# A change to a kernel

A Trainium2 kernel in Tile. Each change is traced through the code before it is run; then its result is given, and at the end why.

## The inputs

From the reference program:

~~~python
D_MODEL = 1024
BATCH = 1
SEQ = 1024
DEPTH = 1
CHUNK = 64
CONV_CH = D_MODEL // 2
CONV_WIDTH = 31
RET_HEADS = 8
RET_DV = (D_MODEL // 2) // RET_HEADS
RET_DK = RET_DV // 2
D_MIX = CONV_CH + RET_HEADS * RET_DV
N_MEM = 256
XATTN_HEADS = 4
XATTN_HEAD_DIM = D_MODEL // XATTN_HEADS
D_FF = 4 * D_MODEL
ROPE_BASE = 10000.0
EPS = 1e-6
IN_SPLITS = (CONV_CH, CONV_CH, RET_HEADS * RET_DK, RET_HEADS * RET_DK, RET_HEADS * RET_DV, RET_HEADS * RET_DV)
D_IN = sum(IN_SPLITS)
GRID_W = 64
CTX_LEN = 256
N_HEADS = 8
N_KV_HEADS = 2
HEAD_DIM = 64
GQA_GROUP = N_HEADS // N_KV_HEADS
ATT_WIDTH = N_HEADS * HEAD_DIM
KV_WIDTH = N_KV_HEADS * HEAD_DIM
CONV_WIDTH_2 = D_MODEL - ATT_WIDTH
CONV_GROUPS = 8
CONV_K = 3
WINDOW = 128
BLOCK = 128
ROPE_THETA = 10000.0
N_EXPERTS = 16
EC_CAPACITY_FACTOR = 2
D_EXPERT = 1024
IN_WIDTH = ATT_WIDTH + 2 * KV_WIDTH + 3 * CONV_WIDTH_2
_drawn_inputs = setup_inputs
def setup_inputs(seed=0):
    out = dict(first_inputs(seed))
    for name, value in second_inputs(seed + 1).items():
        if name != "x":
            out[name + "_2"] = value
    return out
def setup_inputs(seed=0):
    import zlib
    import numpy as np
    out = dict(_drawn_inputs(seed))
    spreads = {}
    factors = {'norm_mix_w': 2.868,
     'conv_b': 3.204,
     'conv_ln_w': 5.297,
     'conv_ln_b': 6.616,
     'ret_gn_w': 6.232,
     'norm_xattn_w': 8.0,
     'norm_mem_w': 8.0,
     'norm_mlp_w': 3.073,
     'ctx_2': 3.867,
     'b_ada_2': 4.615,
     'sink_2': 8.0,
     'g_ffn_2': 3.066}
    for name, (base, spread) in spreads.items():
        noise = np.random.default_rng([zlib.crc32(name.encode()), seed]).standard_normal(out[name].shape)
        drawn = base * np.exp(spread * noise) if base else spread * noise
        out[name] = __import__('jax').numpy.asarray(drawn.astype(out[name].dtype))
    for name, factor in factors.items():
        out[name] = (out[name] * factor).astype(out[name].dtype)
    return out
~~~

## The kernel

This version passes the check below. Parts that the changes do not touch are left out, as marked.

~~~python
import math
from contextlib import ExitStack
import numpy as np
import concourse.bass as bass
import concourse.tile as tile
from concourse import mybir
from concourse._compat import with_exitstack
F32 = mybir.dt.float32
F32R = mybir.dt.float32r
BF = mybir.dt.bfloat16
I32 = mybir.dt.int32
U32 = mybir.dt.uint32
AF = mybir.ActivationFunctionType
OP = mybir.AluOpType
AX = mybir.AxisListType
EPS = 1e-6
MLP_CHUNKS = [2, 2] + [4] * 7
D = 1024
S = 1024
HALF = 512
NEG = -1.0e30
INV_FREQ = [1.0, 0.5623413324356079, 0.3162277638912201, 0.17782793939113617,
# ... lines 23 to 27 left out
def tile_kernel(ctx: ExitStack, tc: tile.TileContext, d, out, stop=None, dbg=None):
    nc = tc.nc
    pe, act, dve, pool = nc.tensor, nc.scalar, nc.vector, nc.gpsimd
    cst = ctx.enter_context(tc.tile_pool(name="cst", bufs=1))
    sb = ctx.enter_context(tc.tile_pool(name="sb", bufs=1))
    psum = ExitStack()
    ps = [psum.enter_context(tc.tile_pool(name="psA", bufs=1, space=bass.MemoryType.PSUM))]
    def new_psum(name):
        psum.close()
        ps[0] = psum.enter_context(tc.tile_pool(name=name, bufs=1, space=bass.MemoryType.PSUM))
    ctx.callback(psum.close)
    dr = ctx.enter_context(tc.tile_pool(name="dr", bufs=1, space=bass.MemoryType.DRAM))
    cnt = [0]
    def nm(s):
        cnt[0] += 1
        return f"{s}_{cnt[0]}"
    def R(i, shape, dt=F32, name="r"):
        return sb.tile(shape, dt, tag=f"R{i}", bufs=1, name=nm(name))
    def T(i, shape, dt=F32, name="t"):
        return sb.tile(shape, dt, tag=f"T{i}", bufs=1, name=nm(name))
    def B(i, name="b"):
        return ps[0].tile([128, 512], F32, tag=f"B{i}", bufs=1, name=nm(name))
    class Ring:
        def __init__(self, items):
            self.items, self.n = list(items), 0
        def __call__(self):
            self.n += 1
            return self.items[(self.n - 1) % len(self.items)]
    tn = {}
    def tiny(shape, role=None, ring=32):
        n = tn.get(role, 0)
        tn[role] = n + 1
        return sb.tile(shape, F32, tag=f"y{role or ''}{n % ring}", bufs=1, name=nm("y"))
    ident = cst.tile([128, 128], F32, name="ident")
    with tc.high_priority(offset=4500):
        nc.sync.dma_start(ident, d["ident"])
    small = cst.tile([128, 216], F32, name="small")
    with tc.high_priority(offset=4000):
        nc.sync.dma_start(small, d["small"])
    kc = cst.tile([128, 40], F32, name="kc")
# ... lines 68 to 79 left out
    def bcast(t, src, n):
        nc.sync.dma_start(t, bass.AP(tensor=src.tensor, offset=src.offset, ap=[[0, 128], [1, n]]))
        return t
    def bc(i, src, n=1024):
        return bcast(R(i, [128, n], name="bc"), src, n)
    def split(hi, lo, src):
        act.activation(hi, src, AF.Copy)
        dve.tensor_sub(lo, src, hi.bitcast(F32))
    raw_ring = [Ring([("raw", i) for i in range(3)])]
    w_ring = [Ring(range(5))]
    def raw_unit(src):
        pre, i = raw_ring[0]()
        raw = sb.tile([128, 1024], F32, tag=f"{pre}{i}", bufs=1, name=nm("raw"))
        nc.sync.dma_start(raw, src)
        return raw
    def wunits(src, i0, n, ahead=1500):
        res = []
        with tc.high_priority(offset=ahead):
            for u in range(i0, i0 + n):
                raw = raw_unit(src[u])
                w = sb.tile([128, 2, 1024], F32R, tag=f"W{w_ring[0]()}", bufs=1, name=nm("w"))
                split(w[:, 0, :], w[:, 1, :], raw)
                res.append(w)
        return res
    def mm3(out_, l, r, first, last):
        pe.matmul(out_, l[0], r[0], start=first, stop=False)
        pe.matmul(out_, l[0], r[1], start=False, stop=False)
        pe.matmul(out_, l[1], r[0], start=False, stop=last)
    def tm_part(p, lhs, units, k0, first, last):
        n = 2 * len(units)
        for k in range(n):
            w = units[k // 2]
            o = (k % 2) * 512
            mm3(p, lhs(k0 + k), (w[:, 0, o:o + 512], w[:, 1, o:o + 512]), first and k == 0, last and k == n - 1)
    def tm_block(p, lhs, units):
        tm_part(p, lhs, units, 0, True, True)
    def fm_block(p, unit, rhs, n=512):
        for k in range(8):
            mm3(p[:, :n], (unit[:, 0, k * 128:(k + 1) * 128], unit[:, 1, k * 128:(k + 1) * 128]),
                rhs(k), k == 0, k == 7)
    def rsqrt_of(ss, scale, n=1, eps=EPS):
        v = tiny([128, n])
        dve.tensor_scalar(v, ss, scale, eps, op0=OP.mult, op1=OP.add)
        s = tiny([128, n])
        act.activation(s, v, AF.Sqrt)
        r = tiny([128, n])
        dve.reciprocal(r, s)
        a = tiny([128, n])
        dve.tensor_mul(a, r, r)
        dve.tensor_mul(a, a, v)
        dve.tensor_scalar(a, a, -0.5, 1.5, op0=OP.mult, op1=OP.add)
        r2 = tiny([128, n])
        dve.tensor_mul(r2, r, a)
        return r2
    junk = cst.tile([128, 1024], BF, name="junk")
    def sumsq(x):
        ss = tiny([128, 1])
        act.activation(junk, x, AF.Square, accum_out=ss)
        return ss
    def row_rstd(x):
        return rsqrt_of(sumsq(x), 1.0 / D)
    def unit_rows(x):
        dve.tensor_scalar(x, x, row_rstd(x), None, op0=OP.mult)
        return x
    def scaled(dst, x, r, gain):
        dve.scalar_tensor_tensor(dst, x, r, gain, op0=OP.mult, op1=OP.mult)
        return dst
    tmod = Ring([4, 5, 7])
    def evac_split(hi, lo, p, gain=None, shift=None):
        if gain is None:
            act.activation(hi, p, AF.Copy)
            dve.tensor_sub(lo, p, hi.bitcast(F32))
        elif shift is None:
            act.activation(hi, p, AF.Copy, scale=gain)
            dve.scalar_tensor_tensor(lo, p, gain, hi.bitcast(F32), op0=OP.mult, op1=OP.subtract)
        else:
            n = p.shape[-1]
            f = T(tmod(), [128, n], name="mod")
            act.activation(f, p, AF.Identity, scale=gain, bias=shift)
            dve.tensor_copy(hi, f)
            dve.tensor_sub(lo, f, hi.bitcast(F32))
    def col(c, k):
        return None if c is None else c[:, k:k + 1]
    def to_fm(xs, regs, banks, name="hT", gain=None, shift=None):
        res = []
        for k, reg in enumerate(regs):
            p = B(banks(), "ptT")
            for j, x in enumerate(xs):
                pe.transpose(p[:, j * 128:(j + 1) * 128], x[:, k * 128:(k + 1) * 128], ident)
            h = R(reg, [128, 2, 512], F32R, name=name)
            evac_split(h[:, 0, :], h[:, 1, :], p, col(gain, k), col(shift, k))
            res.append(h)
        return res
    def fm_pairs(xs, regs, banks, gain, shift=None):
        res = []
        for kp in range(4):
            p = B(banks(), "ptP")
            for kk in range(2):
                for j, x in enumerate(xs):
                    o = kk * 256 + j * 128
                    k = 2 * kp + kk
                    pe.transpose(p[:, o:o + 128], x[:, k * 128:(k + 1) * 128], ident)
            h = R(regs[kp], [128, 2, 2, 256], F32R, name="hP")
            p3 = p.rearrange("p (k n) -> p k n", k=2)
            for kk in range(2):
                k = 2 * kp + kk
                evac_split(h[:, kk, 0, :], h[:, kk, 1, :], p3[:, kk, :], col(gain, k), col(shift, k))
            res.append(h)
        return res
    def pair_rhs(hP, sl):
        def f(k):
            h = hP[k // 2]
            return (h[:, k % 2, 0, sl], h[:, k % 2, 1, sl])
        return f
    def fm_one(x, regs, banks, parts=(0, 1), res=None, gain=None, shift=None):
        res = {} if res is None else res
        for kp in parts:
            p = B(banks(), "pt1")
            for kk in range(4):
                k = 4 * kp + kk
                pe.transpose(p[:, kk * 128:(kk + 1) * 128], x[:, k * 128:(k + 1) * 128], ident)
            h = R(regs[kp], [128, 2, 512], F32R, name="x1T")
            if gain is None:
                evac_split(h[:, 0, :], h[:, 1, :], p)
            else:
                f = T(tmod(), [128, 512], name="mod")
                for kk in range(4):
                    k, cs_ = 4 * kp + kk, rows(kk)
                    act.activation(f[:, cs_], p[:, cs_], AF.Identity, scale=col(gain, k), bias=col(shift, k))
                dve.tensor_copy(h[:, 0, :], f)
                dve.tensor_sub(h[:, 1, :], f, h[:, 0, :].bitcast(F32))
            res[kp] = h
        def f(k):
            h = res[k // 4]
            o = (k % 4) * 128
            return (h[:, 0, o:o + 128], h[:, 1, o:o + 128])
        return f, res
    def tile_of(hT, t):
        half, j = divmod(t, 4)
        def f(k):
            h = hT[half][k]
            return (h[:, 0, j * 128:(j + 1) * 128], h[:, 1, j * 128:(j + 1) * 128])
        return f
    def half_of(hT, half):
        def f(k):
            h = hT[half][k]
            return (h[:, 0, :], h[:, 1, :])
        return f
    def rows(t, n=1):
        return slice(t * 128, (t + n) * 128)
    def dbg_store(name, ap, src):
        if dbg is not None and name in dbg:
            nc.gpsimd.dma_start(dbg[name][ap], src)
    def load(t, src):
        nc.sync.dma_start(t, src)
        return t
    def store(dst, t):
        nc.sync.dma_start(dst, t)
    def dram(shape, name, dt=F32):
        return dr.tile(shape, dt, name=name)
    H = {0: list(range(0, 8)), 1: list(range(8, 16))}
# ... lines 241 to 244 left out
    for half in range(2):
        with tc.high_priority(offset=4000 if half == 0 else 0):
            xs = [load(R([17, 18, 19, 20, 24, 25, 26, 27][half * 4 + j], [128, 1024], name="x"), x_d[rows(half * 4 + j), :])
                  for j in range(4)]
            hT[half] = to_fm([unit_rows(x) for x in xs], H[half], pt, gain=g_in)
    xs = [unit_rows(load(R(28 + j, [128, 1024], name="mem"), d["mem"][rows(j), :])) for j in range(2)]
    memT = fm_pairs(xs, [16, 22, 23, 32], pt, g_mem)
    pos_i = cst.tile([128, 8], I32, name="pos_i")
    load(pos_i, d["positions"])
    posf = cst.tile([128, 8], F32, name="posf")
# ... lines 255 to 259 left out
    TWO_PI = 2 * math.pi
# ... lines 261 to 263 left out
    MAGIC = 12582912.0
    def turns(k, a, unit):
        dve.tensor_scalar(k, a, 1.0 / (TWO_PI * unit), MAGIC, op0=OP.mult, op1=OP.add)
        dve.tensor_scalar(k, k, MAGIC, unit, op0=OP.subtract, op1=OP.mult)
    def less(a, k, c):
        dve.scalar_tensor_tensor(a, k, -c, a, op0=OP.mult, op1=OP.add)
# ... lines 270 to 290 left out
    for c in range(4):
        ua, ub = wunits(d["w_in_fm"], 2 * c, 2)
        for half in range(2):
            sl = slice(half * HALF, (half + 1) * HALF)
            p = B(pm(), "cb")
            fm_block(p, ub, half_of(hT, half))
# ... lines 297 to 301 left out
            dve.tensor_mul(uh, p, sg)
            store(u_d[c][:, sl], uh)
    with tc.high_priority(offset=-3000):
        for c in range(4):
# ... lines 306 to 308 left out
            for s in range(1, 31):
                dve.scalar_tensor_tensor(yc[:, s:], uc[:, :1024 - s], convw[:, c, 30 - s:31 - s], yc[:, s:],
                                         op0=OP.mult, op1=OP.add)
            store(y_d[c], yc)
    qr_d = [dram([128, 2, 512], f"qr_{t}") for t in range(8)]
    v_d = [dram([128, 512], f"v_{t}") for t in range(8)]
    yr_d = [dram([128, 512], f"yr_{t}") for t in range(8)]
    uni = wunits(d["w_in_tm"], 4, 4)
    for t in range(8):
        p = B(pm(), "qk")
# ... lines 319 to 322 left out
        A = T(4 + 2 * (t % 2), [128, 512], name="rotA")
# ... lines 324 to 328 left out
        A = A.rearrange("p (g h f) -> p g h f", g=16, h=2)
        Bt = Bt.rearrange("p (g h f) -> p g h f", g=16, h=2)
        dve.tensor_sub(dst[:, :, 0, :], A[:, :, 0, :], Bt[:, :, 1, :])
        dve.tensor_add(dst[:, :, 1, :], Bt[:, :, 0, :], A[:, :, 1, :])
        store(qr_d[t][:, 0, :], r2)
    uni = wunits(d["w_in_tm"], 8, 4)
    pv_ring = Ring([0, 1])
    uv = uni
    def v_tile(t):
        p = B(pv_ring(), "v")
        tm_block(p, tile_of(hT, t), uv)
        r2 = T(tr2(), [128, 512], name="vt")
        act.activation(r2, p, AF.Copy)
        store(v_d[t], r2)
    M = load(R(21, [128, 8, 128], name="M"), d["decay"].rearrange("p (h i) -> p h i", h=8))
    St = T(7, [128, 512], name="St")
# ... lines 345 to 347 left out
    def retention(t):
# ... lines 349 to 358 left out
        qkT = qkTs[0][:, t % 2, :]
        act.activation(qkT, p, AF.Copy)
        for hh in range(4):
            hs = slice(32 * hh, 32 * hh + 32)
            act.activation(qbd[hs, :, hh, :], p[hs, 0:256].rearrange("p (b i) -> p b i", b=2), AF.Copy)
        PT = []
        for b in range(2):
# ... lines 366 to 371 left out
        for b in range(2):
            p = B(3 + b, "yin")
            for q in range(2):
                ps_ = slice(q * 256, (q + 1) * 256)
                pe.matmul(p[:, ps_], vt[:, rows(2 * b + q)], PT[b][:, ps_], start=True, stop=True)
            pv = p.rearrange("p (q h i) -> p q h i", q=2, h=2)
            for r in range(2):
                act.activation(yF[64 * r:64 * r + 64, 2 * b:2 * b + 2, :], pv[64 * r:64 * r + 64, :, r, :], AF.Copy)
        p = B(2, "yT")
        for q in range(4):
# ... lines 382 to 384 left out
        if t > 0:
            px = B(5, "yx")
            for b in range(2):
                ss = slice(b * 256, (b + 1) * 256)
                pe.matmul(px[:, ss], qkT[:, rows(b)], St[:, ss], start=True, stop=True)
            yx = T(6, [128, 8, 64], name="yx")
            dve.tensor_mul(yx, px.rearrange("p (h e) -> p h e", h=8), xi[:, :, None].to_broadcast([128, 8, 64]))
# ... lines 392 to 394 left out
        if t < 7:
# ... lines 396 to 400 left out
            for b in range(2):
                vs = slice(b * 256, (b + 1) * 256)
                pe.matmul(p[:, vs], kzf[:, rows(b)], vt[:, vs], start=True, stop=True)
            p4 = p.rearrange("p (b h e) -> p b h e", b=2, h=4)
            for hh in range(4):
                hs = slice(32 * hh, 32 * hh + 32)
                act.activation(kvm[hs, :, hh, :], p4[hs, :, hh, :], AF.Copy)
            if t == 0:
                dve.tensor_copy(St, kvm.rearrange("p b h e -> p (b h e)"))
            else:
                for b in range(2):
                    vs = slice(b * 256, (b + 1) * 256)
                    dve.scalar_tensor_tensor(St[:, vs], St[:, vs], g128[:, b:b + 1], kvm[:, b].rearrange("p h e -> p (h e)"),
                                             op0=OP.mult, op1=OP.add)
        st = tiny([128, 8, 6], "bst", 1)
        with tc.high_priority(offset=200):
            mv = tiny([128, 8, 2], "bmv", 2)
            for h in range(8):
                dve.bn_stats(st[:, h, :], yt[:, h, :])
            for h in range(8):
                dve.bn_aggr(mv[:, h, :], st[:, h, :])
            r = rsqrt_of(mv[:, :, 1], 1.0, n=8)
            for h in range(8):
                dve.tensor_scalar(yt[:, h, :], yt[:, h, :], mv[:, h, 0:1], r[:, h:h + 1], op0=OP.subtract, op1=OP.mult)
            ytf = yt.rearrange("p h e -> p (h e)")
            dve.tensor_mul(ytf, rg, ytf)
        store(yr_d[t], ytf)
    for t in range(8):
        v_tile(t)
    ug = wunits(d["w_in_tm"], 0, 4)
    def rg_tile(t):
        p = B(pv_ring(), "rg")
        tm_block(p, tile_of(hT, t), ug)
        r2 = T(tr2(), [128, 512], name="rg")
        act.activation(r2, p, AF.Silu)
        store(qr_d[t][:, 1, :], r2)
    for t in range(4):
        rg_tile(t)
# ... lines 439 to 443 left out
    H = {0: [0, 1, 2, 3, 8, 9, 10, 11], 1: [4, 5, 6, 7, 12, 13, 14, 15]}
    ptl = Ring([6, 7])
    zr = Ring([0, 1, 2, 3])
    def merged_ret(half):
        yr = [R(17 + 2 * half + i, [128, 2, 512], name="yr") for i in range(2)]
        for j in range(4):
            load(yr[j // 2][:, j % 2, :], yr_d[half * 4 + j])
        return to_fm([yr[j // 2][:, j % 2, :] for j in range(4)], H[half][:4], ptl, name="mT", gain=g_ret)
    def merged_conv(half):
        hs = slice(half * HALF, (half + 1) * HALF)
        yh = [R(17 + i, [128, 2, 512], name="yh") for i in range(2)]
        for c in range(4):
            load(yh[c // 2][:, c % 2, :], y_d[c][:, hs])
        zs = []
        for j in range(4):
            p = B(ptl(), "yc")
            for c in range(4):
                pe.transpose(p[:, c * 128:(c + 1) * 128], yh[c // 2][:, c % 2, rows(j)], ident)
            st = tiny([128, 6])
            mv = tiny([128, 2])
            dve.bn_stats(st, p)
            dve.bn_aggr(mv, st)
            r = rsqrt_of(mv[:, 1:2], 1.0)
            z = R(zr(), [128, 512], name="z")
            dve.tensor_scalar(z, p, mv[:, 0:1], r, op0=OP.subtract, op1=OP.mult)
            zs.append(z)
        con = []
        for c in range(4):
# ... lines 472 to 474 left out
            f = R(19 + c % 2, [128, 512], name="zsl")
            act.activation(f, p, AF.Silu, scale=col(ln_w, c), bias=col(ln_b, c))
            m = R(H[half][4 + c], [128, 2, 512], F32R, name="mT")
            split(m[:, 0, :], m[:, 1, :], f)
            con.append(m)
        return con
# ... lines 481 to 484 left out
    for h in range(4):
        uni = wunits(d["xk_fm"], 2 * h, 2)
        p = B(pmem(), "km")
        for b in range(2):
            fm_block(p[:, b * 256:(b + 1) * 256], uni[b], pair_rhs(memT, slice(0, 256)), n=256)
        kt = R(24 + h, [128, 2, 512], F32R, name="Kt")
        evac_split(kt[:, 0, :], kt[:, 1, :], p)
        Kt.append(kt)
    for nb in range(2):
        uni = wunits(d["xv_tm"], 4 * nb, 4)
        for j in range(2):
            p = B(pmem(), "vm")
# ... lines 497 to 503 left out
    def add_out(src, units_src, act_T, tiles, dst_d, name, hxr):
        for nb in range(2):
            uni = wunits(units_src, 4 * nb, 4)
            cs = slice(nb * 512, (nb + 1) * 512)
            for t in tiles:
                x = load(hxr(), src[rows(t), cs])
                p = B(pm(), "wo")
                tm_block(p, tile_of(act_T, t), uni)
                dve.tensor_add(x, p, x)
                store(dst_d[rows(t), cs], x)
                dbg_store(name, (rows(t), cs), x)
    def hx_place():
        return T(hxT(), [128, 512], name="hx")
    def normed(src, half, g, regs, hregs, name):
        xs = []
        for j in range(4):
            x = load(R(regs[j], [128, 1024], name="hin"), src[rows(half * 4 + j), :])
            xs.append(unit_rows(x))
        return to_fm(xs, hregs, pt, name=name, gain=g)
    h1_d = dram([1024, 1024], "h1_d")
    h2_d = dram([1024, 1024], "h2_d")
    HIN = [17, 18, 19, 20]
# ... lines 526 to 530 left out
    def xattn(half):
        oT = []
        for h in range(4):
            uni = wunits(d["xq_fm"], 2 * h, 2)
            qT = []
            for b in range(2):
# ... lines 537 to 542 left out
            for jp in range(2):
                p = B(pt(), "sc")
                for jj in range(2):
                    js = rows(2 * jp + jj)
                    for b in range(2):
                        ks = slice(b * 256, (b + 1) * 256)
                        mm3(p[:, jj * 256:(jj + 1) * 256], (qT[b][:, 0, js], qT[b][:, 1, js]),
                            (Kt[h][:, 0, ks], Kt[h][:, 1, ks]), b == 0, b == 1)
                mx = tiny([128, 2])
                p3 = p.rearrange("p (j m) -> p j m", j=2)
                dve.tensor_reduce(mx, p3, axis=AX.X, op=OP.max)
                nmx = tiny([128, 2])
                dve.tensor_scalar(nmx, mx, -1.0 / 16, None, op0=OP.mult)
                P = T(Pring(), [128, 2, 256], name="P")
                sm = tiny([128, 2])
                for jj in range(2):
                    act.activation(P[:, jj, :], p3[:, jj, :], AF.Exp, bias=nmx[:, jj:jj + 1], scale=1.0 / 16,
                                   accum_out=sm[:, jj:jj + 1])
                rs = tiny([128, 2])
                dve.reciprocal(rs, sm)
                for jj in range(2):
                    dve.tensor_scalar(P[:, jj, :], P[:, jj, :], rs[:, jj:jj + 1], None, op0=OP.mult)
                    Ps.append(P[:, jj, :])
            PT = []
# ... lines 567 to 594 left out
    ones = cst.tile([128, 1], F32, name="ones")
    dve.memset(ones, 1.0)
    cs = cst.tile([128, 16], F32, name="cs")
    act.activation(cs, cvec, AF.Silu)
    def mod_group(g):
        r0, sl = g // 2, slice((g % 2) * 512, (g % 2) * 512 + 512)
        srcs = [(0, r0)] + ([(8, 6 + r0)] if r0 < 2 else [])
        accs = [T(4 + i, [128, 512], name="macc") for i in range(len(srcs))]
# ... lines 603 to 613 left out
        for (_, r), a in zip(srcs, accs):
# ... lines 615 to 617 left out
            dve.tensor_add(row, p[:1, :], ba)
            store(mod_d[r:r + 1, sl], row)
    rr = Ring([0, 1])
    rv = Ring([2, 3])
    UT = {0: [16, 21, 22, 23], 1: [17, 18, 19, 20]}
    ch0 = 0
    for ch, fbs in enumerate(MLP_CHUNKS):
        uT = {0: [], 1: []}
        for fb in range(fbs):
            uni = wunits(d["up_fm"], ch0 + fb, 1)
            for half in range(2):
                p = B(pm(), "up")
# ... lines 630 to 632 left out
                v = T(rv(), [128, 512], name="sq")
                act.activation(v, r, AF.Square)
                ut = R(UT[half][fb], [128, 2, 512], F32R, name="uT")
                dve.tensor_copy(ut[:, 0, :], v)
# ... lines 637 to 644 left out
        for nb, t in order:
            if nb not in uni:
                uni[nb] = wunits(d["down_tm"], ch0 + nb * nu, nu)
            sl = slice(nb * 512, (nb + 1) * 512)
            p = B(pm(), "dn")
            tm_block(p, tile_of(uT, t), uni[nb])
            dve.tensor_add(acc[t][:, sl], p, acc[t][:, sl])
        ch0 += fbs
        if 1 <= ch < 7:
            mod_group(2 * ch - 2)
            mod_group(2 * ch - 1)
    def row_bc(i, r):
        return bc(i, mod_d[r:r + 1, :])
    def gain_of(i, src, r, tmp):
        a = row_bc(i, r)
        g = bc(tmp, src)
        dve.scalar_tensor_tensor(a, a, 1.0, g, op0=OP.add, op1=OP.mult)
        return a
    wf = bc(32, d["norm_f_w"])
    modc = cst.tile([128, 4, 8], F32, name="modc")
# ... lines 665 to 671 left out
    Z = [4, 5, 6, 7, 16, 17, 18, 19]
    zs = []
    for t in range(8):
        x = acc[t]
        dbg_store("h3", (rows(t), slice(0, 1024)), x)
        s1 = sumsq(x)
        dve.tensor_mul(x, x, wf)
        s2 = sumsq(x)
        r = rsqrt_of(s1, 1.0 / D)
        q2 = tiny([128, 1])
        dve.tensor_mul(q2, r, r)
        dve.tensor_mul(q2, q2, s2)
        r2 = rsqrt_of(q2, 1.0 / D)
        r3 = tiny([128, 1])
        dve.tensor_mul(r3, r, r2)
        z = R(Z[t], [128, 1024], name="z")
        dve.tensor_scalar(z, x, r3, None, op0=OP.mult)
        act.activation(x, x, AF.Copy, scale=r)
        store(x2_d[rows(t), :], x)
        zs.append(z)
    cx = [unit_rows(load(R(12 + j, [128, 1024], name="ctx"), d["ctx"][rows(j), :])) for j in range(2)]
    hT2[0] = to_fm(zs[:4], H[0], pt, name="hT2", gain=a1, shift=sh1)
    rope = load(T(8, [128, 2, 8, 32], name="rope"), d["rope"].rearrange("p (c t f) -> p c t f", c=2, t=8))
    def rotate(dst, p, nh, t):
        pv = p.rearrange("p (g f) -> p g f", f=32)
        A = T(2, [128, nh * 64], name="rA")
# ... lines 698 to 702 left out
        A = A.rearrange("p (h x f) -> p h x f", h=nh, x=2)
# ... lines 704 to 708 left out
    def kv_tile(lhs, uni, t, kdst, vdst):
# ... lines 710 to 719 left out
        else:
            act.activation(kr, p[:, 0:128], AF.Copy)
        kd = wk.rearrange("p (h l i e) -> p h l i e", h=2, l=2, i=2)
        kr3 = kr.rearrange("p (h e) -> p h e", h=2)
        for i in range(2):
            act.activation(kd[:, :, 0, i, :], kr3, AF.Copy)
            dve.tensor_sub(kd[:, :, 1, i, :], kr3, kd[:, :, 0, 0, :].bitcast(F32))
        pp = B(pt(), "kT")
        for i in range(4):
            pe.transpose(pp[:, rows(i)], wk[:, rows(i)].bitcast(F32), ident)
        for i in range(4):
            act.activation(kdst[i], pp[:, rows(i)], AF.Copy)
        v2 = vdst.rearrange("p (h l e) -> p h l e", h=2, l=2)
        pv = p[:, 128:256].rearrange("p (h e) -> p h e", h=2)
# ... lines 734 to 739 left out
    def kv_latent(t, uni):
        kv_tile(tile_of(hT2, t), uni, t, [K2[i][:, rows(t)] for i in range(4)], V2[1 + t // 4][:, t % 4, :])
    def q_tile(t, uni):
        p = B(pm(), "q2")
        tm_block(p, tile_of(hT2, t), uni)
        qr = T(t % 2, [128, 512], name="qr")
        rotate(qr, p, 8, t)
        store(q_d[t], qr)
    ukv = wunits(d["w_in2_kv"], 0, 2)
    for t in range(4):
        kv_latent(t, ukv)
# ... lines 751 to 753 left out
    hT2[1] = to_fm(zs[4:], H[1], pt, name="hT2", gain=a1, shift=sh1)
    uq = wunits(d["w_in2_q"], 0, 4)
    for t in range(8):
        q_tile(t, uq)
    ukv = wunits(d["w_in2_kv"], 0, 2)
    for t in range(4, 8):
        kv_latent(t, ukv)
    sink8 = cst.tile([128, 8], F32, name="sink8")
    bcast(sink8, d["sink"], 8)
    nsink = cst.tile([128, 8], F32, name="nsink")
    dve.tensor_scalar(nsink, sink8, -1.0, None, op0=OP.mult)
    wmr = T(7, [128, 512], F32R, name="wmr")
    wm = load(T(8, [128, 512], name="wm"), d["wmask"])
    act.activation(wmr, wm, AF.Copy)
    identr = wmr[:, 384:512]
    at_d = [dram([512, 512], f"at_{h}") for h in range(2)]
    new_psum("psB")
    PO = Ring([5])
    PTB = Ring([6, 7])
    pT = Ring([(0, 1), (2, 3)])
    w_ring[0] = Ring(range(4))
    PW = sb.tile([128, 3, 640], F32, tag="W4", bufs=1, name="PW")
    def p_place(kv, i):
        if kv == 0:
            return R(28 + i, [128, 640], name="P2")
        return R(18, [128, 640], name="P2") if i == 3 else PW[:, i, :]
    def attention(t):
# ... lines 781 to 786 left out
        for r in range(2):
            src = p4[64 * r:64 * r + 64, :, :]
            act.activation(qT[0:64, :, r, :], src, AF.Copy)
            dve.tensor_sub(qT[64:128, :, r, :], src, qT[0:64, :, r, :].bitcast(F32))
        qT = qT.rearrange("p h r i -> p (h r) i")
# ... lines 792 to 794 left out
        for kv in range(2):
            Pl = []
            for hp in range(2):
                sm = tiny([128, 4, 2])
                nmx = tiny([128, 2])
                h0 = 4 * kv + 2 * hp
                for jj in range(2):
                    h = h0 + jj
                    s2 = ps[0].tile([128, 1024], F32, tag=f"D{jj}", bufs=1, name=nm("s2"))
# ... lines 804 to 808 left out
                    for l in range(2):
                        pe.matmul(pc, qT[:, h, :], K2c[:, 2 * kv + l, :], start=(l == 0), stop=(l == 1))
                    mx = tiny([128, 1])
                    with tc.high_priority(offset=1000):
                        dve.tensor_reduce(mx, sc, axis=AX.X, op=OP.max)
                        dve.scalar_tensor_tensor(nmx[:, jj:jj + 1], mx, -0.125, nsink[:, h:h + 1], op0=OP.mult, op1=OP.min)
                    P = p_place(kv, 2 * hp + jj)
                    act.activation(P[:, :256 + nl], sc, AF.Exp, bias=nmx[:, jj:jj + 1], scale=0.125,
                                   accum_out=sm[:, 0, jj:jj + 1])
                    Pl.append(P)
                dve.tensor_add(sm[:, 2, :], sink8[:, h0:h0 + 2], nmx)
                act.activation(sm[:, 1, :], sm[:, 2, :], AF.Exp)
                rs = tiny([128, 2])
                dve.tensor_add(rs, sm[:, 0, :], sm[:, 1, :])
                dve.reciprocal(rs, rs)
                for jj in range(2):
                    P = Pl[2 * hp + jj]
# ... lines 826 to 843 left out
            cor = T(4, [128, 512], name="cor")
            act.activation(cor[64:128, :], po[64:128, :], AF.Copy)
            att = T(5, [128, 512], name="att")
            dve.tensor_add(att[0:64, :], po[0:64, :], cor[64:128, :])
            ao = at_d[t // 4][kv * 256:(kv + 1) * 256, rows(t % 4)].rearrange("(h e) i -> e h i", h=4)
            store(ao, att[0:64, :].rearrange("p (h i) -> p h i", h=4))
    for t in range(8):
        attention(t)
    c_d = {}
    pmc = Ring([0])
    for c in range(4):
        uni = wunits(d["w_in2_fm"], 3 * c, 3)
        uc = R(16, [128, 1024], name="u2")
        yc = R(17, [128, 1024], name="y2")
        for half in range(2):
            sl = slice(half * HALF, (half + 1) * HALF)
            g = T(8, [128, 512], name="cg")
            p = B(pmc(), "cg")
            fm_block(p, uni[0], half_of(hT2, half))
            with tc.high_priority(offset=2000):
                act.activation(g, p, AF.Copy)
            p = B(pmc(), "hv")
            fm_block(p, uni[1], half_of(hT2, half))
            with tc.high_priority(offset=2000):
                dve.tensor_mul(uc[:, sl], p, g)
        with tc.high_priority(offset=2000):
            dve.tensor_scalar(yc, uc, convw2[:, c, 1:2], None, op0=OP.mult)
# ... lines 871 to 873 left out
        for half in range(2):
            sl = slice(half * HALF, (half + 1) * HALF)
            p = B(pmc(), "bg")
            fm_block(p, uni[2], half_of(hT2, half))
            with tc.high_priority(offset=2000):
                dve.tensor_mul(yc[:, sl], p, yc[:, sl])
            store(c_d[c][:, sl], yc[:, sl])
    w_ring[0] = Ring(range(5))
    new_psum("psC")
    gt1 = row_bc(16, 2)
# ... lines 884 to 891 left out
    modc2 = cst.tile([128, 2, 8], F32, name="modc2")
# ... lines 893 to 898 left out
    lbias = cst.tile([128, 16], F32, name="lbias")
    act.activation(lbias, p[:, :16], AF.Copy)
    dve.tensor_mul(wr, wr, modc2[:, 0, :, None].to_broadcast([128, 8, 16]))
    pw = Ring([0, 1, 2, 3])
# ... lines 903 to 906 left out
    def mixed(half):
        m2 = []
        for kp in range(4):
            f = R(mfr(), [128, 2, 512], name="mf")
            for i in range(2):
                k = 2 * kp + i
                load(f[:, i, :], at_d[half][rows(k), :] if k < 4 else c_d[k - 4][:, half * 512:(half + 1) * 512])
            for i in range(2):
                m = R(H[half][2 * kp + i], [128, 2, 512], F32R, name="m2")
                split(m[:, 0, :], m[:, 1, :], f[:, i, :])
                m2.append(m)
        m2 = {half: m2}
        hx = [load(R(24 + 4 * half + j, [128, 1024], name="x2"), x2_d[rows(half * 4 + j), :]) for j in range(4)]
        af = aff[:, :, 32 * half:32 * half + 16]
        for nb in range(2):
            uni = wunits(d["w_out2_tm"], 4 * nb, 4)
            for j in range(4):
                t = half * 4 + j
                x = hx[j]
                p = B(pw(), "wo2")
                tm_block(p, tile_of(m2, t), uni)
                sl = slice(nb * 512, (nb + 1) * 512)
                g = T(gtr(), [128, 512], name="gated")
                dve.tensor_mul(g, p, gt1[:, sl])
                dve.tensor_add(x[:, sl], g, x[:, sl])
                if nb == 0:
                    continue
                fT = R(fTr(), [128, 8, 128], name="x3T")
                for b in range(2):
                    p = B(pr_(), "x3T")
                    for i in range(4):
                        pe.transpose(p[:, rows(i)], x[:, rows(4 * b + i)], ident)
                    act.activation(fT[:, 4 * b:4 * b + 4, :].rearrange("p k i -> p (k i)"), p, AF.Copy)
                pl = B(pr_(), "lg")
                for k in range(8):
                    pe.matmul(pl[:, :16], fT[:, k, :], wr[:, k, :], start=(k == 0), stop=(k == 7))
                r = row_rstd(x)
                dve.scalar_tensor_tensor(af[:, j, :], pl[:, :16], r, lbias, op0=OP.mult, op1=OP.add)
                store(x3_d[rows(t), :], x)
                dbg_store("x3", (rows(t), slice(0, 1024)), x)
                scaled(x, x, r, a2)
                dve.tensor_add(x, x, sh2)
                store(hf_d[rows(t), :], x)
        mx = tiny([128, 4])
        dve.tensor_reduce(mx, af, axis=AX.X, op=OP.max)
        dve.tensor_sub(af, af, mx[:, :, None].to_broadcast([128, 4, 16]))
        act.activation(af, af, AF.Exp)
        sm = tiny([128, 4])
        dve.tensor_reduce(sm, af, axis=AX.X, op=OP.add)
        dve.reciprocal(sm, sm)
        dve.tensor_mul(af, af, sm[:, :, None].to_broadcast([128, 4, 16]))
    mixed(0)
    mixed(1)
# ... lines 960 to 963 left out
    for j in range(4):
        pe.transpose(p[:48, rows(j)], aff[:, j, :], ident)
    act.activation(aT, p[:48, :], AF.Copy)
    top = T(5, [48, 3, 128], name="top")
    G, Iu, If = top[:, 0, :], top[:, 1, :].bitcast(U32), top[:, 2, :]
    for r in range(16):
        sl = slice(8 * r, 8 * r + 8)
        dve.max(G[:, sl], aT)
        dve.max_index(Iu[:, sl], G[:, sl], aT)
        if r < 15:
            dve.match_replace(out=aT, in_to_replace=G[:, sl], in_values=aT, imm_value=-1.0)
    dve.tensor_scalar(If, Iu, kc[:48, 38:39], None, op0=OP.add)
    p = B(4, "GT")
    pe.transpose(p[:, 0:48], G, ident[:48, :48])
    pe.transpose(p[:, 48:96], If, ident[:48, :48])
    gi = T(0, [128, 2, 3, 16], name="gi")
    dve.tensor_copy(gi.rearrange("p a h e -> p (a h e)"), p[:, :96])
    A = gi[:, :, 0, :]
    p = B(5, "rev")
    pe.matmul(p[:, :96], anti, gi.rearrange("p a h e -> p (a h e)"), start=True, stop=True)
    bd = T(1, [128, 2, 3, 16], name="bd")
    dve.tensor_copy(bd.rearrange("p a h e -> p (a h e)"), p[:, :96])
    bv = bd[:, :, 2, :]
    GT = cst.tile([128, 16], F32, name="GT")
    IT = cst.tile([128, 16], U32, name="IT")
    pick = T(2, [128, 2, 16], name="pick")
    dve.tensor_sub(pick[:, 1, :], A[:, 1, :], bv[:, 1, :])
    dve.tensor_tensor(pick[:, 0, :], A[:, 0, :], bv[:, 0, :], op=OP.is_ge)
    dve.tensor_mul(pick[:, 1, :], pick[:, 1, :], pick[:, 0, :])
    dve.tensor_add(IT, pick[:, 1, :], bv[:, 1, :])
    dve.tensor_max(GT, A[:, 0, :], bv[:, 0, :])
    it_last = cst.tile([128, 1], F32, name="it_last")
    dve.tensor_add(it_last, pick[:, 1, 15:16], bv[:, 1, 15:16])
    raw_ring[0] = Ring([("R", i) for i in H[0] + [24, 25, 26, 27, 18, 19, 20, 21]]
                       + [("raw", i) for i in range(3)] + [("R", i) for i in H[1] + [32]])
    PTB = Ring([6, 7])
    gt2 = row_bc(16, 5)
    pga = Ring([0, 1, 2, 3])
    sar = Ring([0, 1])
    xT = {}
    def gather(e):
        xs = R(28, [128, 1024], name="xs")
        nc.gpsimd.indirect_dma_start(out=xs, out_offset=None, in_=hf_d,
                                     in_offset=bass.IndirectOffsetOnAxis(ap=IT[:, e:e + 1], axis=0))
        xT[e] = fm_one(xs, [29, 30], PTB)[0]
    gather(0)
    for e in range(16):
        hh = R(31, [128, 1024], name="hh")
        hreg = [22, 23]
        hT_, hres = None, {}
        for nb in range(2):
            sl = slice(nb * 512, (nb + 1) * 512)
            ua = wunits(d["experts"], e * 24 + nb * 8, 4, 1500 if e + nb else 1)
            p = B(pga(), "ga")
            tm_block(p, xT[e], ua)
            sa = T(sar(), [128, 512], name="sa")
            act.activation(sa, p, AF.Silu)
            uu = wunits(d["experts"], e * 24 + nb * 8 + 4, 4)
            p = B(pga(), "up")
            tm_block(p, xT[e], uu)
            dve.tensor_mul(hh[:, sl], p, sa)
            hT_, hres = fm_one(hh, hreg, PTB, parts=(nb,), res=hres)
        if e < 15:
            gather(e + 1)
        yy = R(17, [128, 1024], name="yy")
        pd = [B(4 + nb, "dn") for nb in range(2)]
        for kp in range(2):
            for nb in range(2):
                ud = wunits(d["experts"], e * 24 + 16 + kp * 4 + nb * 2, 2)
                tm_part(pd[nb], hT_, ud, 4 * kp, kp == 0, kp == 1)
        for nb in range(2):
            sl = slice(nb * 512, (nb + 1) * 512)
            dve.scalar_tensor_tensor(yy[:, sl], pd[nb], GT[:, e:e + 1], gt2[:, sl], op0=OP.mult, op1=OP.mult)
        if e < 15:
            nc.gpsimd.indirect_dma_start(out=x3_d, out_offset=bass.IndirectOffsetOnAxis(ap=IT[:, e:e + 1], axis=0),
                                         in_=yy, in_offset=None, compute_op=OP.add)
    gf = bc(28, d["g_final"])
    iota = bc(29, d["iota"])
    hot = R(31, [128, 1024], F32R, name="hot")
    dve.tensor_scalar(hot, iota, it_last, None, op0=OP.is_equal)
    yr = sb.tile([128, 2, 1024], F32R, tag=f"W{w_ring[0]()}", bufs=1, name=nm("yr"))
    for nb in range(2):
        sl = slice(nb * 512, (nb + 1) * 512)
        split(yr[:, 0, sl], yr[:, 1, sl], yy[:, sl])
    pf_ = Ring([6, 7, 0, 1, 2, 3])
    xs = [raw_unit(x3_d[rows(t), :]) for t in range(8)]
    for t in range(8):
        x = xs[t]
        for nb in range(2):
            sl = slice(nb * 512, (nb + 1) * 512)
            p = B(pf_(), "fin")
            for l in range(2):
                pe.matmul(p, hot[:, rows(t)], yr[:, l, sl], start=(l == 0), stop=(l == 1))
            dve.tensor_add(x[:, sl], p, x[:, sl])
        scaled(x, x, row_rstd(x), gf)
        store(out[rows(t), :], x)
def _tm(W, cols):
    K = W.shape[0]
    res = []
    for c0 in cols:
        b = W[:, c0:c0 + 512].reshape(K // 256, 2, 128, 512)
        res.append(np.transpose(b, (0, 2, 1, 3)).reshape(K // 256, 128, 1024))
    return np.ascontiguousarray(np.concatenate(res, 0))
def _fm(W, cols):
    res = []
    for c0 in cols:
        b = W[:, c0:c0 + 128].reshape(-1, 8, 128, 128)
        res.append(np.transpose(b, (0, 2, 1, 3)).reshape(-1, 128, 1024))
    return np.ascontiguousarray(np.concatenate(res, 0))
def _colp(v):
    return np.ascontiguousarray(v.reshape(-1, 128).T)
def _constants():
    h = np.arange(8, dtype=np.float64)
    lg = np.log1p(-np.exp2(-5.0 - h))
    p = np.arange(128)
    kc = np.zeros((128, 40), np.float32)
    sc = 32.0 ** -0.5
    kc[:, 0:8] = np.exp(lg[None, :] * (127 - p)[:, None])
    kc[:, 8:16] = np.exp(lg[None, :] * (p + 1)[:, None]) * sc
    for b in range(2):
        kc[:, 16 + b] = np.exp(lg[4 * b + p // 32] * 128)
    for hh in range(4):
        kc[:, 18 + hh] = (p // 32 == hh)
    kc[:, 38] = 512.0 * (p >= 32)
    kc[:, 22:38] = np.array(INV_FREQ, np.float32)[None, :]
    j = p[:, None]
    i = p[None, :]
    same = (j // 64) == (i // 64)
    M = np.zeros((128, 8, 128), np.float64)
    for hh in range(8):
        M[:, hh, :] = np.where(same, np.exp(lg[hh] * np.abs(i - j)), np.where(j < i, np.exp(lg[hh] * np.maximum(i - j, 0)), 0.0)) * sc
    row = np.repeat(np.arange(16), 64).astype(np.float32)
    col = np.tile(np.arange(64), 16).astype(np.float32)
    inv = np.array(INV_FREQ, np.float32)
    ang = np.concatenate([row[:, None] * inv, col[:, None] * inv], -1).astype(np.float64)
    rope = np.stack([np.cos(ang), np.sin(ang)], 0).reshape(2, 8, 128, 32)
    rope = np.ascontiguousarray(np.transpose(rope, (2, 0, 1, 3)).reshape(128, 512).astype(np.float32))
    wm = np.zeros((128, 512), np.float32)
    wm[:, 0:128] = np.where(j < i, NEG, 0.0).T
    wm[:, 256:384] = np.where(j > i, NEG, 0.0).T
    wm[:, 384:512] = np.eye(128)
    return {"ident": np.eye(128, dtype=np.float32), "iota": np.arange(1024, dtype=np.float32), "anti": np.ascontiguousarray(np.eye(128, dtype=np.float32)[::-1]), "kconst": kc, "rope": rope, "wmask": wm,
            "decay": M.reshape(128, 1024).astype(np.float32)}
def layout(inputs):
    f = {k: np.asarray(v) for k, v in inputs.items()}
    a = dict(_constants())
    a["x"] = f["x"][0]
    a["positions"] = np.ascontiguousarray(f["positions"].reshape(8, 128).T)
    small = np.zeros((128, 216), np.float32)
    small[:, 0:124] = np.transpose(f["conv_w"].reshape(31, 4, 128), (2, 1, 0)).reshape(128, 124)
    small[:, 124:128] = _colp(f["conv_b"])
    small[:, 128:140] = np.transpose(f["conv_w_2"].reshape(3, 4, 128), (2, 1, 0)).reshape(128, 12)
    small[:, 140:148] = _colp(f["c_2"][0])
    small[:, 148:156] = _colp(f["c_ctx_2"])
    for i, n in enumerate(("norm_mix_w", "norm_xattn_w", "norm_mlp_w", "norm_mem_w")):
        small[:, 156 + 8 * i:164 + 8 * i] = _colp(f[n])
# ... lines 1120 to 1131 left out
    W = f["w_in"]
# ... lines 1133 to 1148 left out
    W = f["w_in_2"][0]
# ... lines 1150 to 1157 left out
    for e in range(16):
        for nb in (0, 512):
            ex += [_tm(wg[e], [nb]), _tm(wu[e], [nb])]
        for kp in (0, 512):
            ex += [_tm(wd[e][kp:kp + 512], [0, 512])]
    a["experts"] = np.concatenate(ex, 0)
    return a
def build(shapes, stop=None, dbg=None):
    import concourse.bacc as bacc
    nc = bacc.Bacc("TRN2", target_bir_lowering=False, num_devices=1)
    d = {n: nc.dram_tensor(n, s, dt, kind="ExternalInput").ap() for n, (s, dt) in shapes.items()}
    out = nc.dram_tensor("out_0_dram", (S, D), F32, kind="ExternalOutput").ap()
    dd = {n: nc.dram_tensor(n, s, F32, kind="ExternalOutput").ap() for n, s in (dbg or {}).items()}
    with tile.TileContext(nc) as tc:
        tile_kernel(tc, d, out, stop=stop, dbg=dd)
    return nc
def kernel(**inputs):
    from concourse.bass_utils import run_bass_kernel_spmd as _run
    arrays = layout(inputs)
    nc = build({n: (v.shape, mybir.dt.from_np(v.dtype)) for n, v in arrays.items()})
    r = _run(nc, [arrays], core_ids=[0])
    return r.results[0]["out_0_dram"].reshape(1, S, D)
~~~

## The check

Each version is built for the chip and then run in the instruction-level simulator with its race detector on. The run must end, and the outputs must be finite and agree with the reference within bounds. A version can fail by a data race, a semaphore race, a deadlock, NaN or inf, wrong values, a read of memory that it has not written, or a refusal by the build. The simulator fills memory that was never written with NaN and refuses most reads of bytes that still belong to an earlier tile. Tile gives a tile its slot at its first write; tiles of one tag take their slots in the order in which the code first writes them, while other ready work may be reordered; a deadlock over slots is found when the kernel is built.

## Change 1, to the kernel above

~~~diff
--- before.py
+++ after.py
@@ -1027,36 +1027,67 @@
             gather(e + 1)
         yy = R(17, [128, 1024], name="yy")
         pd = [B(4 + nb, "dn") for nb in range(2)]
-        for kp in range(2):
-            for nb in range(2):
-                ud = wunits(d["experts"], e * 24 + 16 + kp * 4 + nb * 2, 2)
-                tm_part(pd[nb], hT_, ud, 4 * kp, kp == 0, kp == 1)
-        for nb in range(2):
+        def down(kp, nb):
+            ud = wunits(d["experts"], e * 24 + 16 + kp * 4 + nb * 2, 2)
+            tm_part(pd[nb], hT_, ud, 4 * kp, kp == 0, kp == 1)
+        def gated_rows(nb):
             sl = slice(nb * 512, (nb + 1) * 512)
             dve.scalar_tensor_tensor(yy[:, sl], pd[nb], GT[:, e:e + 1], gt2[:, sl], op0=OP.mult, op1=OP.mult)
         if e < 15:
+            for kp in range(2):
+                for nb in range(2):
+                    down(kp, nb)
+            for nb in range(2):
+                gated_rows(nb)
             nc.gpsimd.indirect_dma_start(out=x3_d, out_offset=bass.IndirectOffsetOnAxis(ap=IT[:, e:e + 1], axis=0),
                                          in_=yy, in_offset=None, compute_op=OP.add)
     gf = bc(28, d["g_final"])
     iota = bc(29, d["iota"])
     hot = R(31, [128, 1024], F32R, name="hot")
     dve.tensor_scalar(hot, iota, it_last, None, op0=OP.is_equal)
+    warm = tiny([128, 1])
+    act.activation(warm, sa[:, 0:1], AF.Square)
+    act.activation(warm, warm, AF.Sqrt)
     yr = sb.tile([128, 2, 1024], F32R, tag=f"W{w_ring[0]()}", bufs=1, name=nm("yr"))
-    for nb in range(2):
-        sl = slice(nb * 512, (nb + 1) * 512)
+    pf_ = Ring([6, 7, 0, 1, 2, 3])
+    ss = cst.tile([128, 2, 8], F32, name="ss")
+    xs = []
+    lo_, hi_ = slice(0, 512), slice(512, 1024)
+    def last_rows(nb):
+        gated_rows(nb)
+        sl = (lo_, hi_)[nb]
         split(yr[:, 0, sl], yr[:, 1, sl], yy[:, sl])
-    pf_ = Ring([6, 7, 0, 1, 2, 3])
+    def add_last(nb, t):
+        x, sl = xs[t], (lo_, hi_)[nb]
+        p = B(pf_(), "fin")
+        for l in range(2):
+            pe.matmul(p, hot[:, rows(t)], yr[:, l, sl], start=(l == 0), stop=(l == 1))
+        dve.tensor_add(x[:, sl], p, x[:, sl])
+        act.activation(junk[:, sl], x[:, sl], AF.Square, accum_out=ss[:, nb, t:t + 1])
+        if nb == 0:
+            pool.tensor_mul(x[:, sl], x[:, sl], gf[:, sl])
+    down(0, 0)
+    down(1, 0)
+    last_rows(0)
+    down(0, 1)
     xs = [raw_unit(x3_d[rows(t), :]) for t in range(8)]
-    for t in range(8):
-        x = xs[t]
-        for nb in range(2):
-            sl = slice(nb * 512, (nb + 1) * 512)
-            p = B(pf_(), "fin")
-            for l in range(2):
-                pe.matmul(p, hot[:, rows(t)], yr[:, l, sl], start=(l == 0), stop=(l == 1))
-            dve.tensor_add(x[:, sl], p, x[:, sl])
-        scaled(x, x, row_rstd(x), gf)
-        store(out[rows(t), :], x)
+    for t in range(6):
+        add_last(0, t)
+    down(1, 1)
+    for t in range(6, 8):
+        add_last(0, t)
+    last_rows(1)
+    for t4 in (0, 4):
+        for t in range(t4, t4 + 4):
+            add_last(1, t)
+        sm = tiny([128, 4])
+        dve.tensor_add(sm, ss[:, 0, t4:t4 + 4], ss[:, 1, t4:t4 + 4])
+        r = rsqrt_of(sm, 1.0 / D, 4)
+        for t in range(t4, t4 + 4):
+            x, rt = xs[t], r[:, t - t4:t - t4 + 1]
+            act.activation(x[:, lo_], x[:, lo_], AF.Copy, scale=rt)
+            scaled(x[:, hi_], x[:, hi_], rt, gf[:, hi_])
+            store(out[rows(t), :], x)
 def _tm(W, cols):
     K = W.shape[0]
     res = []
~~~

### Trace

1. The diff, hunk by hunk.
- `down(kp, nb)` and `gated_rows(nb)` wrap the old loops. They touch `pd` (B4, B5), `hT_` (R22, R23), `yy` (R17) and W and raw tags.
- For `e < 15` the same calls run in the old order, followed by the scatter. For `e == 15` they move after the loop.
- `warm` is new: a Square of `sa[:, 0:1]`, then a Sqrt in place on a tiny tile.
- `yr` takes its W tag as before, but now before expert 15's down weights are drawn.
- `ss` is a new cst tile [128, 2, 8]; `pf_` moves up.
- `last_rows`, `add_last` and a new order follow: down(0,0), down(1,0), last_rows(0), down(0,1), the loads of `x3_d`, six `add_last(0, t)`, down(1,1), two more, last_rows(1), then two groups of four rows.
- The normalisation is split by column half, with `pool.tensor_mul` on the low half.

2. Experts 0 to 14. For e = 0, `down` runs (0,0), (0,1), (1,0), (1,1), as the removed loops did, with `kp == 0` as first and `kp == 1` as last on each bank. Then `gated_rows(0)`, `gated_rows(1)` and the scatter follow. The closures read `e`, `pd`, `hT_` and `yy` at call time, which is the current trip. e = 7 and e = 14 behave alike. After the loop `e` is 15, so the tail's `e * 24 + 16 + kp * 4 + nb * 2` gives 376, 380, 378, 382, the right units. Nothing changes in meaning here.

3. `warm`. Who wrote `sa[:, 0:1]`? The last `sa` is expert 15's nb = 1 tile, written by `act.activation(sa, p, AF.Silu)`. No later printed line writes a tile of tag T0 or T1, so the name still holds its slot. The second activation reads `warm` after the first wrote it; a square is not negative. This closes.

4. R tags reused by the tail. `gf` takes R28 after gather(15)'s `xs`, whose readers are the transposes inside `gather`. `iota` takes R29 after `xT[15]`, whose last readers are expert 15's gate and up matmuls, coded earlier. `hot` takes R31 after `hh`, whose last readers are the transposes in `fm_one(hh, hreg, PTB, ...)`. The deferred `down` calls read R22 and R23 only. So none of these tiles waits for the deferred work.

5. The raw ring. Its length is 8 + 8 + 3 + 8 + 1 = 28. From the `xs` loads on, eight items are held by `xs` and down(1,1) draws two more, ten in all, below 28. Does a weight load wait for an `xs` row? No: items 9 and 10 are different tags. Earlier raw tiles release once `split` has read them.

6. The W ring, which is where `yr` sits. After attention the code has `w_ring[0] = Ring(range(5))`, so there are five tags W0 to W4, each with `bufs=1`. Every unit of `wunits` draws one: `w = sb.tile([128, 2, 1024], F32R, tag=f"W{w_ring[0]()}", bufs=1, ...)`. Call the tag drawn by `yr` Wk. No other draw separates `yr` from `down(0, 0)`. Counting modulo 5:
- `yr`: Wk.
- down(0,0), two units: Wk+1, Wk+2.
- down(1,0), two units: Wk+3, Wk+4.
- down(0,1), two units: Wk, Wk+1.
- down(1,1), two units: Wk+2, Wk+3.
So the first unit of down(0,1) shares the single slot of `yr`. In the old code no weight unit was drawn after `yr`, so the question did not arise there.

7. Which of the two gets Wk first? The slot goes to a tile at its first write, and tiles of one tag are first written in code order. The first write of `yr` is `split(yr[:, 0, sl], yr[:, 1, sl], yy[:, sl])` inside `last_rows(0)`. The first write of down(0,1)'s unit is the `split` in the `wunits` call one line later. So `yr` holds Wk first and the weight unit must wait for its release. The `high_priority(offset=1500)` around `wunits` does not alter the order of first writes within one tag.

8. When is `yr` released? After all its accessors. The last are the matmuls of `add_last(1, t)`, which read `yr[:, l, sl]` for the high half, and also the writes of that half in `last_rows(1)`. Following the needs backwards:
- `last_rows(1)` calls `gated_rows(1)`, which reads `pd[1]`.
- `pd[1]` is finished by down(0,1) and down(1,1).
- down(0,1) runs `tm_part(pd[1], hT_, ud, 0, True, False)`, whose k = 0 and k = 1 matmuls read the unit in Wk.
- That unit's `split` waits for the slot of `yr`.
- The slot of `yr` waits for `last_rows(1)` and `add_last(1, 7)`.
This is a closed cycle. Could the tile split by half? No: `yr` is one tile [128, 2, 1024] with one release. Could the other order rescue it? Only if the unit were first written before `yr`, which step 7 rules out.

9. Do left-out lines change the count? The cycle depends only on the ring being length 5 and on the draws between `yr` and down(0,1), all printed. The last printed assignment to `w_ring[0]` is `Ring(range(5))`; lines 884 to 963 have gaps, but nothing printed there resets it, and the tail uses the same ring for `yr` as the passing code.

10. The remaining places. PSUM: `fin` uses B6, B7, B0 to B3, while `pd` stays on B4 and B5, so an open group on `pd[1]` between down(0,1) and down(1,1) is not disturbed by the `fin` groups' clearing. The Trainium skill confines that clearing to the bank written.

11. `pool.tensor_mul(x[:, sl], x[:, sl], gf[:, sl])` has SBUF operands only, so the skill's ban on GpSimd touching PSUM is not met. Its Square is issued before it on the same x, so the sum of squares uses the value without the gain; the tile's access history orders read before write.

12. The arithmetic. `sm` adds both halves of four rows, `rsqrt_of(sm, 1.0 / D, 4)` returns [128, 4], and the low half gets gain then rate while the high half gets both in `scaled`. This equals the old formula. `ss` columns are each written once before the add reads them. `x3_d` is loaded after expert 14's scatter in code order, and expert 15 has none.

13. Weighing. Values, banks and operands hold up; the decisive place is the W ring. `yr`, written in its low half early, occupies the slot that down(0,1)'s first weight unit needs, while the release of `yr` needs that same product. It does not depend on timing, so the build's scheduler should run out of ready work and report a deadlock over slots before any simulation.

Verdict before the run: it deadlocks (chance of passing: 4 in 100).

### Result

The version deadlocked.

~~~text
DeadlockException: Deadlock detected!
Tile w_3970_20955 (needed by I-20956, InstActivation from kernel.py::86) is waiting for a slot of tag 'W2' of pool 'sb' (bufs=1); all of that tag's slots are held by yr_3960_20904.
If the tiles on a line above must be live at the same time, raise bufs= for their tag or give some of them another tag.
  line 1208, in kernel: nc = build({n: (v.shape, mybir.dt.from_np(v.dtype)) for n, v in arrays.items()})
  line 1202, in build: with tile.TileContext(nc) as tc:
~~~

## Trying a fix

Steps 6 to 8 found this fault: `yr_3960_20904` holds tag `W2`, and the waiting `w_3970_20955` is the first unit of `down(0, 1)`, five W draws later. Since `yr` outlives eight such draws, those units must cycle over the other four tags.

~~~diff
--- before.py
+++ after.py
@@ -1049,5 +1049,7 @@
     act.activation(warm, sa[:, 0:1], AF.Square)
     act.activation(warm, warm, AF.Sqrt)
-    yr = sb.tile([128, 2, 1024], F32R, tag=f"W{w_ring[0]()}", bufs=1, name=nm("yr"))
+    wy = w_ring[0]()
+    yr = sb.tile([128, 2, 1024], F32R, tag=f"W{wy}", bufs=1, name=nm("yr"))
+    w_ring[0] = Ring([(wy + i) % 5 for i in range(1, 5)])
     pf_ = Ring([6, 7, 0, 1, 2, 3])
     ss = cst.tile([128, 2, 8], F32, name="ss")
~~~

With `yr` on W2, the eight down units take W3, W4, W0, W1 and again W3, W4, W0, W1. Each second holder waits only for `down(0, 0)` or `down(1, 0)`, neither of which needs `last_rows(1)`, so the cycle is gone. No tag or byte is added. The remaining risk is a hidden fault in the reordered tail, such as a race around `x3_d`, `xs` or the Pool multiply, which this deadlock kept from being simulated. Chance of passing: 86 in 100.

The patched version passed the check.

The run confirms that the four-tag ring removes the deadlock, and the whole tail passes; it was not run on a chip. The patch cures the fault and keeps the whole change. Behind `yr` the weight units are split into four tags instead of five. "must cycle over the other four tags" is too strong: `yr` could instead leave the W ring, for example as halves on R29 and R30.

## Why change 1 failed

The rule that decides the case comes from the check's description: a tile takes its slot at its first write, and tiles of one tag are first written in code order. The tile written second needs the release of the first, so with a single slot it must not feed anything that any write or read of the first tile waits for. In the passing kernel the same `yr` line was safe because no `wunits` call followed it.

On a chip. The build stops while the instructions are being ordered, so no program exists and nothing reaches a chip.

The trace in hindsight. Steps 6 to 8 decided it and hold: the ring count modulo 5, the first-write order, and the dependence of `yr`'s release on `pd[1]`. One sentence of step 4 is too narrow: the deferred `down` calls also read their raw tiles, some of which sit on R tags of the raw ring, but by the printed lists none on R28, R29 or R31, so its conclusion stands.

Recounted: the tail's units are 376, 380, 378 and 382; the raw ring has 28 items, ten of them drawn from the `xs` loads on. Step 9 named left-out lines, but only noted that no printed line resets the ring. The pass of the patched version supports steps 3, 4, 5, 10, 11 and 12, whose lines it keeps, in the simulator and without testing any of them alone. The trace named no second fault, and none showed.

To carry over. When work is moved behind a tile that draws its tag from a shared ring, count the ring's draws from that tile's own draw to its last use. If a later tile lands on the same single slot, check whether any use of the holder depends on it.
